# Early load of the second layer-norm rows into their own buffers, and a new interleaving of block 1's mix, layer norm and query with the late convolution projections

A Trainium2 kernel in raw Bass, reviewed for correctness before it was run.

## The reference

~~~python
import jax, jax.numpy as jnp
from jax import lax
import numpy as np
D_MODEL = 1024
BATCH = 1
SEQ = 512
DEPTH = 1
CONV_WIDTH = D_MODEL // 2
CONV_K = 3
GLA_HEADS = 4
GLA_DV = (D_MODEL // 2) // GLA_HEADS
GLA_DK = GLA_DV // 2
GLA_K = GLA_HEADS * GLA_DK
GLA_V = GLA_HEADS * GLA_DV
GLA_GATE_RANK = 16
GLA_TAU = 16.0
GLA_CHUNK = 64
MIX_WIDTH = CONV_WIDTH + GLA_V
IN_COLS = 3 * CONV_WIDTH + 2 * GLA_K + 2 * GLA_V + GLA_GATE_RANK
PEER_HEADS = 8
PEER_N_KEYS = 128
PEER_N_EXPERTS = PEER_N_KEYS * PEER_N_KEYS
PEER_TOPK = 16
PEER_QDIM = 256
PEER_HALF = PEER_QDIM // 2
PEER_BLOCK = 128
LN_EPS = 1e-5
RMS_EPS = 1e-6
kernel_name = "hybrid_conv_gla_peer_deepnorm_adaln"
def _layernorm(x, g, b):
    xf = x.astype(jnp.float32)
    mu = jnp.mean(xf, axis=-1, keepdims=True)
    var = jnp.mean(jnp.square(xf - mu), axis=-1, keepdims=True)
    return ((xf - mu) * lax.rsqrt(var + LN_EPS) * g.astype(jnp.float32)
            + b.astype(jnp.float32)).astype(x.dtype)
def _short_conv_mixer(gate_b, gate_c, hval, conv_w):
    u = gate_c * hval
    seq = u.shape[1]
    up = jnp.pad(u, ((0, 0), (CONV_K - 1, 0), (0, 0)))
    z = sum(conv_w[j] * up[:, j:j + seq] for j in range(CONV_K))
    return gate_b * z
def _gla_chunked(q, k, v, g):
    bsz, seq, nh, dk = q.shape
    dv = v.shape[-1]
    nc = seq // GLA_CHUNK
    def to_chunks(a):
        return a.reshape(bsz, nc, GLA_CHUNK, nh, a.shape[-1]).transpose(0, 3, 1, 2, 4)
    q, k, v, g = (to_chunks(a.astype(jnp.float32)) for a in (q, k, v, g))
    b = jnp.cumsum(g, axis=3)
    b_last = b[:, :, :, -1:, :]
    qe = q * jnp.exp(b)
    ke = k * jnp.exp(-b)
    kl = k * jnp.exp(b_last - b)
    causal = jnp.tril(jnp.ones((GLA_CHUNK, GLA_CHUNK), dtype=bool))
    attn = jnp.einsum('bhncd,bhnmd->bhncm', qe, ke)
    attn = jnp.where(causal, attn, 0.0)
    o_intra = jnp.einsum('bhncm,bhnme->bhnce', attn, v)
    kv = jnp.einsum('bhncd,bhnce->bhnde', kl, v)
    decay = jnp.exp(b_last[:, :, :, 0, :])
    def step(state, inp):
        kv_n, dec_n = inp
        return dec_n[..., None] * state + kv_n, state
    init = jnp.zeros((bsz, nh, dk, dv), jnp.float32)
    _, s_prev = lax.scan(step, init, (jnp.moveaxis(kv, 2, 0), jnp.moveaxis(decay, 2, 0)))
    s_prev = jnp.moveaxis(s_prev, 0, 2)
    o_inter = jnp.einsum('bhncd,bhnde->bhnce', qe, s_prev)
    o = o_intra + o_inter
    return o.transpose(0, 2, 3, 1, 4).reshape(bsz, seq, nh, dv)
def _peer(h, peer_wq, peer_subkeys, peer_u, peer_v):
    bsz, seq, dm = h.shape
    ntok = bsz * seq
    t = h.reshape(ntok, dm)
    q = (t @ peer_wq).reshape(ntok, PEER_HEADS, 2, PEER_HALF)
    s = jnp.einsum('thpd,hpnd->thpn', q.astype(jnp.float32), peer_subkeys.astype(jnp.float32))
    s1, i1 = lax.top_k(s[:, :, 0], PEER_TOPK)
    s2, i2 = lax.top_k(s[:, :, 1], PEER_TOPK)
    cand = (s1[..., :, None] + s2[..., None, :]).reshape(ntok, PEER_HEADS, PEER_TOPK * PEER_TOPK)
    cidx = (i1[..., :, None] * PEER_N_KEYS + i2[..., None, :]).reshape(ntok, PEER_HEADS, PEER_TOPK * PEER_TOPK)
    top, pos = lax.top_k(cand, PEER_TOPK)
    idx = jnp.take_along_axis(cidx, pos, axis=-1)
    gate = jax.nn.softmax(top, axis=-1).astype(h.dtype)
    nb = ntok // PEER_BLOCK
    def block(args):
        tb, ib, gb = args
        u = peer_u[ib]
        a = jax.nn.gelu(jnp.einsum('thkd,td->thk', u, tb), approximate=False)
        vv = peer_v[ib]
        return jnp.einsum('thk,thkd->td', gb * a, vv)
    out = lax.map(block, (t.reshape(nb, PEER_BLOCK, dm),
                          idx.reshape(nb, PEER_BLOCK, PEER_HEADS, PEER_TOPK),
                          gate.reshape(nb, PEER_BLOCK, PEER_HEADS, PEER_TOPK)))
    return out.reshape(bsz, seq, dm)
def setup_inputs(seed: int = 0) -> dict:
    key = jax.random.key(seed)
    ks = jax.random.split(key, 20)
    beta = (8.0 * DEPTH) ** -0.25
    f32 = jnp.float32
    nrm = lambda k, shape, s: (jax.random.normal(k, shape, f32) * s)
    return {
        "x": nrm(ks[0], (BATCH, SEQ, D_MODEL), 1.0),
        "c": nrm(ks[1], (BATCH, D_MODEL), 1.0),
        "w_mod": nrm(ks[2], (D_MODEL, 6 * D_MODEL), 0.5 * D_MODEL ** -0.5),
        "b_mod": nrm(ks[3], (6 * D_MODEL,), 0.02),
        "w_in": nrm(ks[4], (D_MODEL, IN_COLS), D_MODEL ** -0.5),
        "conv_w": nrm(ks[5], (CONV_K, CONV_WIDTH), CONV_K ** -0.5),
        "gla_gate_up": nrm(ks[6], (GLA_GATE_RANK, GLA_K), GLA_GATE_RANK ** -0.5),
        "gla_gate_bias": nrm(ks[7], (GLA_K,), 0.1),
        "gla_norm_g": 1.0 + nrm(ks[8], (GLA_V,), 0.02),
        "w_out": nrm(ks[9], (MIX_WIDTH, D_MODEL), beta * MIX_WIDTH ** -0.5),
        "ln1_g": 1.0 + nrm(ks[10], (D_MODEL,), 0.02),
        "ln1_b": nrm(ks[11], (D_MODEL,), 0.02),
        "peer_wq": nrm(ks[12], (D_MODEL, PEER_HEADS * PEER_QDIM), D_MODEL ** -0.5),
        "peer_subkeys": nrm(ks[13], (PEER_HEADS, 2, PEER_N_KEYS, PEER_HALF), PEER_HALF ** -0.5),
        "peer_u": nrm(ks[14], (PEER_N_EXPERTS, D_MODEL), D_MODEL ** -0.5),
        "peer_v": nrm(ks[15], (PEER_N_EXPERTS, D_MODEL), beta),
        "ln2_g": 1.0 + nrm(ks[16], (D_MODEL,), 0.02),
        "ln2_b": nrm(ks[17], (D_MODEL,), 0.02),
    }
def reference(x, c, w_mod, b_mod, w_in, conv_w, gla_gate_up, gla_gate_bias, gla_norm_g,
              w_out, ln1_g, ln1_b, peer_wq, peer_subkeys, peer_u, peer_v, ln2_g, ln2_b):
    alpha = (2.0 * DEPTH) ** 0.25
    bsz, seq, _ = x.shape
    for _layer in range(DEPTH):
        mod = jax.nn.silu(c) @ w_mod + b_mod
        shift1, scale1, gate1, shift2, scale2, gate2 = (m[:, None, :] for m in jnp.split(mod, 6, axis=-1))
        h = x * (1.0 + scale1) + shift1
        proj = h @ w_in
        offs = np.cumsum([CONV_WIDTH, CONV_WIDTH, CONV_WIDTH, GLA_K, GLA_K, GLA_V, GLA_V]).tolist()
        cb, cc, ch, q, k, v, r, glr = jnp.split(proj, offs, axis=-1)
        y_conv = _short_conv_mixer(cb, cc, ch, conv_w)
        log_a = jax.nn.log_sigmoid((glr @ gla_gate_up + gla_gate_bias).astype(jnp.float32)) / GLA_TAU
        o = _gla_chunked(q.reshape(bsz, seq, GLA_HEADS, GLA_DK) * (GLA_DK ** -0.5),
                         k.reshape(bsz, seq, GLA_HEADS, GLA_DK),
                         v.reshape(bsz, seq, GLA_HEADS, GLA_DV),
                         log_a.reshape(bsz, seq, GLA_HEADS, GLA_DK))
        o = o * lax.rsqrt(jnp.mean(jnp.square(o), axis=-1, keepdims=True) + RMS_EPS)
        o = o.reshape(bsz, seq, GLA_V) * gla_norm_g.astype(jnp.float32)
        y_gla = (o * jax.nn.silu(r.astype(jnp.float32))).astype(x.dtype)
        y_mix = jnp.concatenate([y_conv, y_gla], axis=-1) @ w_out
        x = _layernorm(alpha * x + (1.0 + gate1) * y_mix, ln1_g, ln1_b)
        h2 = x * (1.0 + scale2) + shift2
        y_ffn = _peer(h2, peer_wq, peer_subkeys, peer_u, peer_v)
        x = _layernorm(alpha * x + (1.0 + gate2) * y_ffn, ln2_g, ln2_b)
    return x
_drawn_inputs = setup_inputs
def setup_inputs(seed=0):
    import zlib
    import numpy as np
    out = dict(_drawn_inputs(seed))
    spreads = {}
    factors = {'gla_norm_g': 3.039, 'ln2_g': 2.868, 'ln2_b': 2.874}
    for name, (base, spread) in spreads.items():
        noise = np.random.default_rng([zlib.crc32(name.encode()), seed]).standard_normal(out[name].shape)
        drawn = base * np.exp(spread * noise) if base else spread * noise
        out[name] = __import__('jax').numpy.asarray(drawn.astype(out[name].dtype))
    for name, factor in factors.items():
        out[name] = (out[name] * factor).astype(out[name].dtype)
    return out
~~~

## The kernel before

This version passed the check below.

Parts that the change does not touch are left out, as marked.

~~~python
from contextlib import ExitStack
import concourse.bass as bass
from concourse import mybir
F32 = mybir.dt.float32
U32 = mybir.dt.uint32
ALU = mybir.AluOpType
ACT = mybir.ActivationFunctionType
P = 128
LN_EPS = 1e-5
RMS_EPS = 1e-6
GLA_TAU = 16.0
CHUNK = 64
TOPK = 16
RING = 8
STEP = 2
LOWEST = -3.0e38
def build(nc, x, c, w_mod, b_mod, w_in, conv_w, gla_gate_up, gla_gate_bias, gla_norm_g, w_out,
          ln1_g, ln1_b, peer_wq, peer_subkeys, peer_u, peer_v, ln2_g, ln2_b, out):
    _, SEQ, D = x.shape
    KC = D // P
    NB = SEQ // P
    CW = conv_w.shape[1]
    CC = CW // P
    RANK, GK = gla_gate_up.shape
    GV = gla_norm_g.shape[0]
    GH = GV // P
    GP = GK // P
    DK = GK // GH
    NCH = SEQ // CHUNK
    HEADS, _, NKEYS, HALF = peer_subkeys.shape
    QD = 2 * HALF
    NG = HEADS * NB
    ALPHA = 2.0 ** 0.25
    assert NB == 4 and HALF == P and NKEYS == P
    ctx = ExitStack()
    with ctx:
        def sb(name, shape, dt=F32):
            return ctx.enter_context(nc.sbuf_tensor(name, shape, dt))
        def psum(name):
            return ctx.enter_context(nc.psum_tensor(name, [P, 1024], F32))
        def sem(name):
            return ctx.enter_context(nc.semaphore(name))
        u_ring = sb("u_ring", [P, RING, D])
        v_ring = sb("v_ring", [P, RING, D])
        x_sb = sb("x_sb", [P, NB, D])
        hT = sb("hT", [P, KC, SEQ])
        h2 = sb("h2", [P, NB, D])
        mixT = sb("mixT", [P, KC, SEQ])
        rows = sb("rows", [P, 6 * D])
        mid = sb("mid", [P, 6656])
        gx = sb("gx", [P, 3 * 1024])
        wq_sb = sb("wq_sb", [P, KC, QD])
        misc = sb("misc", [P, 2 * SEQ])
        ident = sb("ident", [P, P])
        ones = sb("ones", [P, P])
        causal = sb("causal", [P, P])
        prow = sb("prow", [32, P])
        pcol = sb("pcol", [P, 32])
        siluc = sb("siluc", [P, KC])
        modc = sb("modc", [P, 2 * KC])
        gate_up = sb("gate_up", [RANK, GK])
        w_ring = u_ring[:, :, :].rearrange("p a b -> p (a b)").rearrange("p (s k c) -> p s k c", s=4, k=KC)
        m_ring = v_ring[:, :, :].rearrange("p a b -> p (a b)").rearrange("p (s c) -> p s c", s=4)
        wout = v_ring
        h2f = h2[:, :, :].rearrange("p a b -> p (a b)")
        cgate = h2f[:, 0:CC * SEQ].rearrange("p (c t) -> p c t", c=CC)
        uconv = h2f[:, CC * SEQ:2 * CC * SEQ].rearrange("p (c t) -> p c t", c=CC)
        q_ = mid[:, 0:1024].rearrange("p (c t) -> p c t", c=GP)
        k_ = mid[:, 1024:2048].rearrange("p (c t) -> p c t", c=GP)
        v_ = mid[:, 2048:4096].rearrange("p (b e) -> p b e", b=NB)
        r_ = mid[:, 4096:6144].rearrange("p (h t) -> p h t", h=GH)
        glr = mid[0:RANK, 6144:6656]
        gx0, gx1, gx2 = (gx[:, 1024 * i:1024 * (i + 1)] for i in range(3))
        restart = misc[:, SEQ:2 * SEQ]
        attn = misc[:, :].rearrange("p (i b t) -> p i b t", i=2, b=NB)
        wqf = wq_sb[:, :, :].rearrange("p k c -> p (k c)")
        klT = wqf[:, 0:1024].rearrange("p (c b d) -> p c b d", c=GP, b=NB)
        state = [wqf[:, o:o + (NCH - 1) * P].rearrange("p (n e) -> p n e", e=P) for o in (1024, 0)]
        sq = gx1.rearrange("p (i t) -> p i t", i=2)
        rms = gx2.rearrange("p (i t) -> p i t", i=2)
        diag = mid[:, 0:2048].rearrange("p (s t) -> p s t", s=TOPK)
        ln_ts = [mid[:, 2048:3072], mid[:, 5120:6144]]
        fold_tmp = mixT[:, KC - 2:KC, :].rearrange("p k t -> p (k t)")
        qT = mid[:, 4096:5120].rearrange("p (a t) -> p a t", a=2)
        sk_sb = misc[:, 0:2 * HALF].rearrange("p (a n) -> p a n", a=2)
        skT = misc[:, 2 * HALF:4 * HALF].rearrange("p (a n) -> p a n", a=2)
        yacc = mixT[:, :, :].rearrange("p a b -> p (a b)").rearrange("p (b d) -> p b d", b=NB)
        at = [0]
        def small(shape, dt=F32):
            n = 1
            for s in shape:
                n *= s
            v = gx[:, at[0]:at[0] + n]
            at[0] += n
            if dt is not F32:
                v = v.bitcast(dt)
            if len(shape) == 2:
                v = v.rearrange("p (a b) -> p a b", a=shape[0])
            if len(shape) == 3:
                v = v.rearrange("p (a b c) -> p a b c", a=shape[0], b=shape[1])
            return v
        rest = small([2, NKEYS])
        best = small([2, TOPK])
        besti = small([2, TOPK], U32)
        bestf = small([2, TOPK])
        cand = small([TOPK, TOPK])
        cand2 = small([TOPK, TOPK])
        pos = small([TOPK], U32)
        part = small([TOPK, 2], U32)
        partf = small([TOPK, 2])
        pick = small([TOPK, 2, TOPK])
        keys = small([TOPK, 2])
        top = small([2, TOPK])
        ntop = small([2, 1])
        expo = small([2, TOPK])
        esum = small([2, 1])
        rsum = small([1])
        dots = small([2, TOPK])
        act_ = small([2, TOPK])
        coef = small([2, TOPK])
        stats = small([2, 6])
        mv = small([2])
        std = small([1])
        rstd = small([1])
        seq16 = sb("seq16", [P, TOPK])
        idx = sb("idx", [P, NB, TOPK], U32)
        mod_cols = rows[:, 0:2 * D]
        lng, lnb = rows[:, 0:D], rows[:, D:2 * D]
        gate1, shift2, scale2, gate2 = (rows[:, D * i:D * (i + 1)] for i in (2, 3, 4, 5))
        pa, pb, pc, pd = psum("pa"), psum("pb"), psum("pc"), psum("pd")
        bank = [t[:, 512 * i:512 * (i + 1)] for t in (pa, pb, pc, pd) for i in range(2)]
        yps = [pa, pb]
        sps = [pd[:, 512 * i:512 * i + 256].rearrange("p (a n) -> p a n", a=2) for i in range(2)]
        s_par = sem("params_landed")
        s_bmod = sem("b_mod_landed")
        s_x = sem("x_landed")
        s_m = [sem(f"w_mod_landed{i}") for i in range(4)]
        s_w = [sem(f"w_in_landed{i}") for i in range(4)]
        s_lnr = sem("ln_rows_landed")
        s_ln2r = sem("ln2_rows_landed")
        s_wo = sem("w_out_landed")
        s_wq = sem("wq_landed")
        s_u = [sem(f"u_landed{i}") for i in range(RING)]
        s_v = [sem(f"v_landed{i}") for i in range(RING)]
        s_out = sem("out_stored")
        s_const = sem("constants_made")
        s_zero = sem("rows_zeroed")
        s_colps = sem("param_columns_in_psum")
        s_col = sem("param_columns_ready")
        s_xt = sem("x_transposed")
        s_xte = sem("x_transposes_copied")
        s_mu = sem("w_mod_tile_used")
        s_mc = sem("mod_columns_in_psum")
        s_mce = sem("mod_columns_ready")
        s_h = sem("hT_ready")
        s_job = sem("projection_in_psum")
        s_ja = sem("projection_copied_by_scalar")
        s_jv = sem("projection_read_by_vector")
        s_rb = sem("mod_rows_in_psum")
        s_rbe = sem("mod_rows_ready")
        s_z = sem("gate_in_psum")
        s_gs = sem("gate_step_of_scalar")
        s_gv = sem("gate_step_of_vector")
        s_klp = sem("klT_in_psum")
        s_klt = sem("klT_ready")
        s_kv = sem("kv_in_psum")
        s_st = sem("state_ready")
        s_at = sem("scores_of_attention_in_psum")
        s_am = sem("attention_masked")
        s_o = sem("o_in_psum")
        s_sq = sem("o_squared")
        s_ms = sem("mean_square_in_psum")
        s_msv = sem("mean_square_read")
        s_rt = sem("rms_root_ready")
        s_mix = sem("mix_ready")
        s_wg = sem("w_out_rows_gated")
        s_fold = sem("h2_rows_folded")
        s_x1g = sem("x1_product_ready")
        s_x1 = sem("x1_ready")
        s_wop = sem("w_out_product_in_psum")
        s_lv = sem("ln_variance_ready")
# ... lines 182 to 200 left out
        s_yr = sem("y_read")
        s_fin = sem("result_ready")
        WT = 256
        tiles = [12, 6, 7, 8, 9, 10, 11, 2, 4, 0, 3, 5, 1]
        q_tile, k_tile, v_tile, r_tile, g_tile = 6, 7, 8, 10, 12
        HALF_SEQ = SEQ // 2
# ... lines 207 to 238 left out
        MT = 3 * KC
# ... lines 240 to 246 left out
        @block.sync
        def _(sp):
            sp.dma_start(prow[0:8, :], c.rearrange("a (k p) -> (a k) p", p=P)).then_inc(s_par, 16)
            sp.dma_start(prow[8:10, :], gla_gate_bias.rearrange("(k p) -> k p", p=P)).then_inc(s_par, 16)
            sp.dma_start(prow[10:14, :], gla_norm_g.rearrange("(k p) -> k p", p=P)).then_inc(s_par, 16)
            sp.dma_start(prow[14:26, :], conv_w.rearrange("j (k p) -> (j k) p", p=P)).then_inc(s_par, 16)
            def load_mod(i):
                k, col = mod_tile(i)
                if i >= 4:
                    sp.wait_ge(s_mu, i - 3)
                sp.dma_start(m_ring[:, i % 4, :], w_mod[k * P:(k + 1) * P, col:col + 2 * D]).then_inc(s_m[i % 4], 16)
            def load_win(n):
                if n >= 4:
                    sp.wait_ge(s_job, last_job[n - 4] + 1)
                col = WT * tiles[n]
                width = min(WT, w_in.shape[1] - col)
                sp.dma_start(w_ring[:, w_slot(n), :, 0:width],
                             w_in[:, col:col + width].rearrange("(k p) c -> p k c", p=P)).then_inc(s_w[w_slot(n)], 16)
            for i in range(4):
                load_mod(i)
            sp.wait_ge(s_zero, 1)
            sp.dma_start(rows[0:1, :], b_mod.rearrange("(a n) -> a n", a=1)).then_inc(s_bmod, 16)
            sp.dma_start(x_sb[:, :, :], x[0].rearrange("(b p) d -> p b d", p=P)).then_inc(s_x, 16)
            for i in range(4, KC):
                load_mod(i)
            sp.dma_start(gate_up[:, :], gla_gate_up).then_inc(s_wq, 16)
            for n in range(4):
                load_win(n)
            i = KC
            for n in range(4, len(tiles)):
                for _ in range(6 if n == 4 else 4):
                    if i < MT:
                        load_mod(i)
                        i += 1
                load_win(n)
                if n == 7:
                    sp.wait_ge(s_mce, 2)
                    sp.dma_start(lng, ln1_g.partition_broadcast(P)).then_inc(s_lnr, 16)
                    sp.dma_start(lnb, ln1_b.partition_broadcast(P)).then_inc(s_lnr, 16)
                if n == 9:
                    sp.wait_ge(s_mu, MT)
                    sp.dma_start(wout[:, :, :], w_out.rearrange("(k p) n -> p k n", p=P)).then_inc(s_wo, 16)
            sp.wait_ge(s_o, GH)
            sp.dma_start(wq_sb[:, :, :], peer_wq[:, 0:QD].rearrange("(k p) c -> p k c", p=P)).then_inc(s_wq, 16)
            sp.dma_start(sk_sb, peer_subkeys[0].rearrange("a n d -> n a d")).then_inc(s_wq, 16)
            sp.wait_ge(s_qe, NB)
            with sp.Fori(1, HEADS) as h:
                sp.wait_ge(s_ske, h)
                sp.dma_start(wq_sb[:, :, :], peer_wq[:, bass.ds(h * QD, QD)].rearrange("(k p) c -> p k c", p=P)).then_inc(s_wq, 16)
                sp.dma_start(sk_sb, peer_subkeys[bass.ds(h, 1)].rearrange("o a n d -> n (o a) d")).then_inc(s_wq, 16)
            sp.wait_ge(s_x1, NB)
            sp.dma_start(lng, ln2_g.partition_broadcast(P)).then_inc(s_ln2r, 16)
            sp.dma_start(lnb, ln2_b.partition_broadcast(P)).then_inc(s_ln2r, 16)
            for b in range(NB):
                for half in range(2):
                    cols = slice(D // 2 * half, D // 2 * (half + 1))
                    sp.wait_ge(s_fin, 2 * b + half + 1)
                    sp.dma_start(out[0, b * P:(b + 1) * P, cols], x_sb[:, b, cols]).then_inc(s_out, 16)
            sp.wait_ge(s_out, 16 * 2 * NB)
        @block.gpsimd
        def _(pool):
            nc.gpsimd.memset(rows[:, :], 0.0).then_inc(s_zero, 1)
            nc.gpsimd.memset(ident[:, :], 0.0)
            nc.gpsimd.memset(ones[:, :], 1.0)
            nc.gpsimd.memset(causal[:, :], 1.0)
            nc.gpsimd.memset(restart, 1.0)
            nc.gpsimd.iota(seq16[:, :], [[1, TOPK]], base=0, channel_multiplier=0,
                           allow_small_or_imprecise_dtypes=True)
            pool.drain()
            nc.gpsimd.affine_select(out=ident[:, :], in_=ident[:, :], compare_op=ALU.not_equal, fill=1.0,
                                    base=0, pattern=[[-1, P]], channel_multiplier=1)
            nc.gpsimd.affine_select(out=causal[:, :], in_=causal[:, :], compare_op=ALU.is_ge, fill=0.0,
                                    base=0, pattern=[[1, P]], channel_multiplier=-1)
            nc.gpsimd.memset(restart.rearrange("p (n t) -> p n t", t=CHUNK)[:, :, 0:1], 0.0)
            pool.drain()
            nc.gpsimd.memset(causal[0:CHUNK, CHUNK:P], 0.0).then_inc(s_const, 1)
            def gather(ring, table, idx_col, landed):
                pool.indirect_dma_start(ring, None, table[:, :],
                                        bass.IndirectOffsetOnAxis(ap=idx_col, axis=0)).then_inc(landed, 16)
            def gather_u(b, s):
                gather(u_ring[:, s % RING, :], peer_u, idx[:, b, s:s + 1], s_u[s % RING])
            def gather_v(b, s):
                gather(v_ring[:, s % RING, :], peer_v, idx[:, b, s:s + 1], s_v[s % RING])
            def x1(b, half):
                if half == 0:
                    pool.wait_ge(s_h2, b + 1)
                    nc.gpsimd.tensor_tensor(x_sb[:, b, :], x_sb[:, b, :], lng, ALU.mult).then_inc(s_x1g, 1)
                else:
                    pool.wait_ge(s_x1g, b + 1)
                    nc.gpsimd.tensor_tensor(x_sb[:, b, :], x_sb[:, b, :], lnb, ALU.add).then_inc(s_x1, 1)
            def slot(h, b, g, u=True, v=True, x1_blocks=()):
                if u:
                    pool.wait_ge(s_idx, g + 1)
                    pool.nop(nofuse=True)
                for s in range(TOPK):
                    if g is 0 and s < RING and s % 2 == 0:
                        pool.wait_ge(s_job, used_up(s // 2))
                        pool.nop(nofuse=True)
# ... lines 345 to 356 left out
            def times(dst, a, b):
                return nc.gpsimd.tensor_tensor(dst, a, b, ALU.mult)
            def plus(dst, a, b):
                return nc.gpsimd.tensor_tensor(dst, a, b, ALU.add)
            pool.wait_ge(s_rbe, 6)
            pool.wait_ge(s_lnr, 32)
            times(fold_tmp, lnb, scale2)
            pool.drain()
            plus(shift2, shift2, fold_tmp)
            times(scale2, scale2, lng).then_inc(s_fold, 1)
            pool.wait_ge(s_wo, 16)
            for k in range(KC):
                times(wout[:, k, :], wout[:, k, :], gate1).then_inc(s_wg, 1)
            slot(0, 0, 0, v=False)
            pool.wait_ge(s_idx, 2)
# ... lines 372 to 397 left out
        def _(act):
# ... lines 399 to 492 left out
            def turned(b):
                act.wait_ge(s_tp, b + 1)
                copy(hT[:, :, b * P:(b + 1) * P],
                     pc[:, :].rearrange("p (k t) -> p k t", k=KC)).then_inc(s_tpe, 1)
            def query(b):
                act.wait_ge(s_qp, b + 1)
                copy(qT[:, :, b * P:(b + 1) * P],
# ... lines 500 to 526 left out
            copy_job(n_first + 2)
            query(0)
            copy_job(n_first + 3)
            softmax_top(0, 0)
            ln_root(2)
            turned(1)
            query(1)
            softmax_top(1, 1)
            gelu(0, 0)
            diagonals(0, 0)
            ln_root(3)
            turned(2)
            query(2)
            ln_root(4)
            turned(3)
            query(3)
            mod_rows(range(6, 8))
            for b in range(1, NB):
# ... lines 545 to 558 left out
        def _(dve):
            dve.wait_ge(s_col, 1)
            dve.wait_ge(s_bmod, 16)
            for i in range(MT):
# ... lines 563 to 565 left out
                nc.vector.scalar_tensor_tensor(out=acc, in0=m_ring[:, i % 4, :], scalar=siluc[:, k:k + 1],
                                               in1=acc, op0=ALU.mult, op1=ALU.add).then_inc(s_mu, 1)
                dve.drain()
            dve.wait_ge(s_gs, 1)
            nc.vector.scalar_tensor_tensor(out=gx0, in0=gx0, scalar=0.0, in1=gx1, op0=ALU.min, op1=ALU.subtract)
            dve.drain()
            for i in range(GP):
                last = nc.vector.tensor_tensor_scan(gx1[:, SEQ * i:SEQ * (i + 1)], restart,
                                                    gx0[:, SEQ * i:SEQ * (i + 1)], 0.0, ALU.mult, ALU.add)
            last.then_inc(s_gv, 1)
            dve.drain()
# ... lines 577 to 581 left out
            dve.wait_ge(s_gs, 2)
            qf, kf = mid[:, 0:1024], mid[:, 1024:2048]
            nc.vector.scalar_tensor_tensor(out=qf, in0=qf, scalar=float(DK) ** -0.5, in1=gx0,
                                           op0=ALU.mult, op1=ALU.mult)
            dve.wait_ge(s_gs, 3)
            nc.vector.tensor_tensor(gx2, kf, gx2, ALU.mult).then_inc(s_gv, 1)
            dve.wait_ge(s_gs, 4)
            dve.drain()
            nc.vector.tensor_tensor(kf, kf, gx1, ALU.mult).then_inc(s_gv, 1)
            def conv_job(j):
                _, kind, i, _, lo, hi = jobs[j]
                dve.wait_ge(s_job, j + 1)
                src = bank[job_bank[j]][:, 0:hi - lo]
                if kind == "ch":
                    at_cc = next(m for m, job in enumerate(jobs) if job[1:3] == ("cc", i) and job[4] == lo)
                    dve.wait_ge(s_ja, read_by[at_cc][1])
                    nc.vector.tensor_tensor(uconv[:, i, lo:hi], src, cgate[:, i, lo:hi], ALU.mult).then_inc(s_jv, 1)
                    return
                y = mixT[:, i, :]
                tap = [pcol[:, 14 + CC * t + i:15 + CC * t + i] for t in range(3)]
                dve.drain()
                nc.vector.tensor_scalar(y[:, lo:hi], uconv[:, i, lo:hi], tap[2], None, ALU.mult)
                dve.drain()
                for back in (1, 2):
                    at = max(lo, back)
                    nc.vector.scalar_tensor_tensor(out=y[:, at:hi], in0=uconv[:, i, at - back:hi - back],
                                                   scalar=tap[2 - back], in1=y[:, at:hi],
                                                   op0=ALU.mult, op1=ALU.add)
                    dve.drain()
                nc.vector.tensor_tensor(y[:, lo:hi], y[:, lo:hi], src, ALU.mult).then_inc(s_jv, 1)
            ebt = gx0.rearrange("p (c t) -> p c t", c=GP)
            def states(i):
# ... lines 614 to 617 left out
                for n in range(1, NCH - 1):
                    last = nc.vector.scalar_tensor_tensor(
                        out=state[i][:, n, :], in0=state[i][:, n - 1, :],
                        scalar=ebt[:, i, CHUNK * n + CHUNK - 1:CHUNK * (n + 1)], in1=kv[:, n // 2, n % 2, :],
                        op0=ALU.mult, op1=ALU.add)
                    dve.drain() if n < NCH - 2 else last.then_inc(s_st, 1)
            def mask(hd):
# ... lines 625 to 630 left out
            def normalise(hd):
                dve.wait_ge(s_ms, hd + 1)
                nc.vector.tensor_scalar(rms[:, hd % 2, :], bank[2 + hd % 2], 1.0 / P, RMS_EPS,
                                        ALU.mult, ALU.add).then_inc(s_msv, 1)
                dve.wait_ge(s_rt, hd + 1)
                nc.vector.reciprocal(rms[:, hd % 2, :], rms[:, hd % 2, :])
                dve.drain()
                y = mixT[:, CC + hd, :]
                nc.vector.tensor_tensor(y, bank[4 + hd % 2], rms[:, hd % 2, :], ALU.mult)
                dve.drain()
                nc.vector.scalar_tensor_tensor(out=y, in0=y, scalar=pcol[:, 10 + hd:11 + hd], in1=r_[:, hd, :],
                                               op0=ALU.mult, op1=ALU.mult).then_inc(s_mix, 1)
            conv = n_attn
            states(0)
# ... lines 645 to 661 left out
            conv_job(conv + 11)
            def standardise(n, ln_t, dst):
                for i in range(2):
                    nc.vector.bn_stats(stats[:, i, :], ln_t[:, 512 * i:512 * (i + 1)])
                dve.drain()
                nc.vector.bn_aggr(mv, stats)
                dve.drain()
                nc.vector.tensor_scalar(mv[:, 1:2], mv[:, 1:2], LN_EPS, None, ALU.add).then_inc(s_lv, 1)
                dve.wait_ge(s_ls, n)
                nc.vector.reciprocal(rstd, std)
                dve.drain()
                nc.vector.tensor_scalar(dst, ln_t, mv[:, 0:1], rstd, ALU.subtract, ALU.mult)
                dve.drain()
            def add_x(b):
                dve.wait_ge(s_wop, b + 1)
                nc.vector.scalar_tensor_tensor(out=ln_ts[b % 2], in0=x_sb[:, b, :], scalar=ALPHA,
                                               in1=mix_ps(b)[:, :],
                                               op0=ALU.mult, op1=ALU.add).then_inc(s_lnz, 1)
                dve.drain()
            def front(b):
                standardise(b + 1, ln_ts[b % 2], x_sb[:, b, :])
                nc.vector.tensor_tensor(h2[:, b, :], x_sb[:, b, :], scale2, ALU.mult)
                dve.drain()
                nc.vector.tensor_tensor(h2[:, b, :], h2[:, b, :], shift2, ALU.add).then_inc(s_h2, 1)
                dve.drain()
            def top16(values, best_, where, rest_):
# ... lines 688 to 697 left out
            def select(g, b):
# ... lines 699 to 705 left out
                nc.vector.tensor_tensor(cand, best[:, 0, :].unsqueeze(2).to_broadcast((P, TOPK, TOPK)),
                                        best[:, 1, :].unsqueeze(1).to_broadcast((P, TOPK, TOPK)), ALU.add)
                nc.vector.tensor_copy(bestf, besti)
                dve.drain()
                top16(cand.rearrange("p a b -> p (a b)"), top[:, par, :], pos, cand2.rearrange("p a b -> p (a b)"))
                nc.vector.tensor_scalar(ntop[:, par, :], top[:, par, 0:1], -1.0, None, ALU.mult).then_inc(s_top, 1)
                dve.drain()
                nc.vector.tensor_scalar(part[:, :, 0], pos, 4, None, ALU.logical_shift_right)
# ... lines 714 to 720 left out
                dve.drain()
                nc.vector.tensor_tensor(pick, pick, bestf.unsqueeze(1).to_broadcast(whole), ALU.mult)
                dve.drain()
                nc.vector.tensor_reduce(keys, pick, mybir.AxisListType.X, ALU.add)
                dve.drain()
                nc.vector.scalar_tensor_tensor(out=idx[:, b, :], in0=keys[:, :, 0], scalar=float(NKEYS),
                                               in1=keys[:, :, 1], op0=ALU.mult, op1=ALU.add).then_inc(s_idx, 1)
                dve.drain()
            def add_y(g, b, into_new):
                dve.wait_ge(s_vu, 16 * g + 16)
                y = yps[b % 2][:, :]
                if into_new:
                    nc.vector.tensor_copy(yacc[:, b, :], y).then_inc(s_yr, 1)
                else:
                    nc.vector.tensor_tensor(yacc[:, b, :], yacc[:, b, :], y, ALU.add).then_inc(s_yr, 1)
            def dot(b, g, s):
                dve.wait_ge(s_u[s % RING], 16 * (2 * g + s // RING + 1))
                row = u_ring[:, s % RING, :]
                nc.vector.tensor_tensor_reduce(out=row, in0=row, in1=h2[:, b, :], scale=1.0, scalar=0.0,
                                               op0=ALU.mult, op1=ALU.add,
                                               accum_out=dots[:, b % 2, s:s + 1]).then_inc(s_dot, 1)
            def weights(b, g):
                dve.wait_ge(s_exp, g + 1)
                nc.vector.reciprocal(rsum, esum[:, b % 2, :])
                dve.drain()
                dve.wait_ge(s_gel, g + 1)
                nc.vector.scalar_tensor_tensor(out=coef[:, b % 2, :], in0=act_[:, b % 2, :], scalar=rsum,
                                               in1=expo[:, b % 2, :], op0=ALU.mult, op1=ALU.mult).then_inc(s_coef, 1)
            def slot(h, b, g, more=True):
                if more:
                    select(g + 1, (b + 1) % NB)
                for s in range(TOPK):
                    dot(b, g, s)
                weights(b, g)
            def prepare(b):
                dve.wait_ge(s_x1, b + 1)
                dve.drain()
                nc.vector.tensor_tensor(ln_ts[b % 2], yacc[:, b, :], gate2, ALU.mult)
                dve.drain()
                nc.vector.scalar_tensor_tensor(out=ln_ts[b % 2], in0=x_sb[:, b, :], scalar=ALPHA, in1=ln_ts[b % 2],
                                               op0=ALU.mult, op1=ALU.add)
            def finish(g, b):
                ln_t = ln_ts[b % 2]
                dve.wait_ge(s_vu, 16 * g + 16)
                nc.vector.tensor_tensor(yacc[:, b, :], yps[b % 2][:, :], gate2, ALU.mult).then_inc(s_yr, 1)
                dve.drain()
                nc.vector.tensor_tensor(ln_t, ln_t, yacc[:, b, :], ALU.add)
                dve.drain()
                standardise(NB + b + 1, ln_t, ln_t)
                for half in range(2):
                    cols = slice(D // 2 * half, D // 2 * (half + 1))
                    nc.vector.tensor_tensor(ln_t[:, cols], ln_t[:, cols], lng[:, cols], ALU.mult)
                    dve.drain()
                    nc.vector.tensor_tensor(x_sb[:, b, cols], ln_t[:, cols], lnb[:, cols], ALU.add).then_inc(s_fin, 1)
            add_x(0)
            front(0)
            conv_job(n_first)
            conv_job(n_first + 1)
            select(0, 0)
            conv_job(n_first + 4)
            conv_job(n_first + 5)
            for s in range(RING // 2):
                dot(0, 0, s)
            add_x(1)
            front(1)
            conv_job(n_first + 6)
            conv_job(n_first + 7)
            for s in range(RING // 2, RING):
                dot(0, 0, s)
            select(1, 1)
            for s in range(RING, TOPK):
                dot(0, 0, s)
            weights(0, 0)
            for s in range(RING // 2):
                dot(1, 1, s)
            add_x(2)
            front(2)
            add_x(3)
            for s in range(RING // 2, RING):
                dot(1, 1, s)
            front(3)
            select(2, 2)
            for s in range(RING, TOPK):
                dot(1, 1, s)
            weights(1, 1)
            add_y(0, 0, True)
            for b in range(2, NB):
                slot(0, b, b)
                add_y(b - 1, b - 1, True)
            nc.vector.memset(yacc[:, NB - 1, :], 0.0)
            dve.drain()
            with dve.Fori(1, HEADS - 1) as h:
                for b in range(NB):
                    g = h * NB + b
                    slot(h, b, g)
                    add_y(g - 1, (b - 1) % NB, False)
            dve.wait_ge(s_ln2r, 32)
            dve.wait_ge(s_rbe, 8)
            for b in range(NB):
                g = NG - NB + b
                slot(HEADS - 1, b, g, more=b < NB - 1)
                if b == 0:
                    add_y(g - 1, NB - 1, False)
                else:
                    prepare(b - 1)
                    finish(g - 1, b - 1)
            prepare(NB - 1)
            finish(NG - 1, NB - 1)
        @block.tensor
        def _(pe):
            pe.wait_ge(s_const, 1)
            pe.wait_ge(s_par, 64)
            nc.tensor.transpose(bank[6][:, 0:26], prow[0:26, :], ident[0:26, 0:26]).then_inc(s_colps, 1)
            pe.wait_ge(s_x, 16)
            for k in range(KC):
                if k >= 2:
                    pe.wait_ge(s_xte, k - 1)
                for b in range(NB):
                    mm = nc.tensor.transpose(bank[4 + k % 2][:, b * P:(b + 1) * P], x_sb[:, b, k * P:(k + 1) * P],
                                             ident[:, :])
                mm.then_inc(s_xt, 1)
# ... lines 842 to 984 left out
            def subkeys(h):
# ... lines 986 to 988 left out
                mm.then_inc(s_skp, 1)
            def mix(b):
                if b == 1:
                    pe.wait_ge(s_ja, read_by[n_first + 3][1])
# ... lines 993 to 996 left out
                for half in range(2):
                    for n, k in enumerate([CC, CC + 1, CC + 2, 0, 1, CC + 3, 2, 3]):
                        if b == 0 and half == 0:
# ... lines 1000 to 1005 left out
                            if k == 2:
                                pe.wait_ge(s_jv, read_by[conv + 11][1])
                            pe.wait_ge(s_wg, k + 1)
                        mm = nc.tensor.matmul(mix_ps(b)[:, 512 * half:512 * (half + 1)], mixT[:, k, b * P:(b + 1) * P],
                                              wout[:, k, 512 * half:512 * (half + 1)], start=n == 0, stop=n == KC - 1)
                mm.then_inc(s_wop, 1)
            def turn(b):
                pe.wait_ge(s_h2, b + 1)
                if b > 0:
# ... lines 1015 to 1017 left out
                mm.then_inc(s_tp, 1)
            def query(b):
                pe.wait_ge(s_tpe, b + 1)
                for p in range(2):
                    for k in range(KC):
                        mm = nc.tensor.matmul(pc[:, 512 * p:512 * p + P], wq_sb[:, k, p * P:(p + 1) * P],
                                              hT[:, k, b * P:(b + 1) * P], start=k == 0, stop=k == KC - 1)
                mm.then_inc(s_qp, 1)
            def first_scores(b):
                pe.wait_ge(s_qe, b + 1)
                scores(b, b)
            def front(b):
                turn(b)
                query(b)
                first_scores(b)
            def next_query(h, p):
                if p == 0:
                    pe.wait_ge(s_wq, 16 * (2 * h + 3))
                    pe.wait_ge(s_ske, h)
                for k in range(KC):
                    mm = nc.tensor.matmul(pc[:, 512 * p:512 * (p + 1)], wq_sb[:, k, p * P:(p + 1) * P],
                                          hT[:, k, :], start=k == 0, stop=k == KC - 1)
                if p == 1:
                    mm.then_inc(s_qp, 1)
                    pe.wait_ge(s_qe, NB + h)
                    subkeys(h)
            def weigh(g, b, experts=range(TOPK)):
                if not (isinstance(g, int) and g < 2):
                    pe.wait_ge(s_yr, g - 1)
                for s in experts:
                    pe.wait_ge(s_diag, 16 * g + s + 1)
                    pe.wait_ge(s_v[s % RING], 16 * (2 * g + s // RING + 1))
                    for half in range(2):
                        mm = nc.tensor.matmul(yps[b % 2][:, 512 * half:512 * (half + 1)], diag[:, s, :],
                                              v_ring[:, s % RING, 512 * half:512 * (half + 1)],
                                              start=s == 0, stop=s == TOPK - 1)
                    mm.then_inc(s_vu, 1)
            mix(0)
            subkeys(0)
            project(n_first)
            project(n_first + 1)
            pe.wait_ge(s_ske, 1)
            turn(0)
            pe.wait_ge(s_lnz, 1)
            project(n_first + 2)
            query(0)
            project(n_first + 3)
            first_scores(0)
            project(n_first + 4)
            project(n_first + 5)
            mix(1)
            project(n_first + 6)
            project(n_first + 7)
            front(1)
            mix(2)
            mix(3)
            front(2)
            pe.wait_ge(s_lnz, NB)
            weigh(0, 0, range(RING))
            front(3)
            mod_rows(range(6, 8))
            weigh(0, 0, range(RING, TOPK))
            weigh(1, 1, range(RING))
            pe.wait_ge(s_rbe, 8)
            next_query(1, 0)
            next_query(1, 1)
            pe.wait_ge(s_ske, 2)
            scores(NB, 0)
            weigh(1, 1, range(RING, TOPK))
            scores(NB + 1, 1)
            weigh(2, 2)
            with pe.Fori(1, HEADS - 1) as h:
                for b in range(NB):
                    g = h * NB + b
                    if b == 2:
                        pe.wait_ge(s_ske, h + 2)
                    scores(g + 2, (b + 2) % NB)
                    weigh(g - 1, (b - 1) % NB)
                    if b < 2:
                        next_query(h + 1, b)
            for b in range(NB):
                g = NG - NB + b
                if b < 2:
                    scores(g + 2, b + 2)
                weigh(g - 1, (b - 1) % NB)
            weigh(NG - 1, NB - 1)
_INS = ["x", "c", "w_mod", "b_mod", "w_in", "conv_w", "gla_gate_up", "gla_gate_bias", "gla_norm_g", "w_out",
        "ln1_g", "ln1_b", "peer_wq", "peer_subkeys", "peer_u", "peer_v", "ln2_g", "ln2_b"]
def kernel(**inputs):
    import numpy as np
    import concourse.bacc as bacc
    from concourse.bass_utils import run_bass_kernel_spmd
    nc = bacc.Bacc("TRN2", target_bir_lowering=False, num_devices=1)
    arrays, args = {}, []
    for name in _INS:
        a = np.ascontiguousarray(inputs[name])
        arrays[f"in_{name}"] = a
        args.append(nc.dram_tensor(f"in_{name}", a.shape, mybir.dt.from_np(a.dtype), kind="ExternalInput").ap())
    args.append(nc.dram_tensor("out_0", inputs["x"].shape, F32, kind="ExternalOutput").ap())
# ... lines 1117 to 1120 left out
~~~

## The change

The change takes the second layer norm's gain and bias off the tail of the kernel. They get their own homes, a dead part of `mid` and the spent `gate1` row, so they can be loaded long before the last blocks need them. It also pulls block 1 forward: TensorE issues `mix(1)` before projections `n_first + 4` to `n_first + 7`, and VectorE normalises block 1 straight after `select(0, 0)`. The remaining projections then fill the gaps around `turn(1)`, `query(1)` and `first_scores(1)`, so the second selection starts sooner.

~~~diff
--- before.py
+++ after.py
@@ -80,8 +80,9 @@
         rms = gx2.rearrange("p (i t) -> p i t", i=2)
         diag = mid[:, 0:2048].rearrange("p (s t) -> p s t", s=TOPK)
         ln_ts = [mid[:, 2048:3072], mid[:, 5120:6144]]
         fold_tmp = mixT[:, KC - 2:KC, :].rearrange("p k t -> p (k t)")
+        ln2g = mid[:, 3072:4096]
         qT = mid[:, 4096:5120].rearrange("p (a t) -> p a t", a=2)
         sk_sb = misc[:, 0:2 * HALF].rearrange("p (a n) -> p a n", a=2)
         skT = misc[:, 2 * HALF:4 * HALF].rearrange("p (a n) -> p a n", a=2)
         yacc = mixT[:, :, :].rearrange("p a b -> p (a b)").rearrange("p (b d) -> p b d", b=NB)
@@ -126,8 +127,9 @@
         idx = sb("idx", [P, NB, TOPK], U32)
         mod_cols = rows[:, 0:2 * D]
         lng, lnb = rows[:, 0:D], rows[:, D:2 * D]
         gate1, shift2, scale2, gate2 = (rows[:, D * i:D * (i + 1)] for i in (2, 3, 4, 5))
+        ln2b = gate1
         pa, pb, pc, pd = psum("pa"), psum("pb"), psum("pc"), psum("pd")
         bank = [t[:, 512 * i:512 * (i + 1)] for t in (pa, pb, pc, pd) for i in range(2)]
         yps = [pa, pb]
         sps = [pd[:, 512 * i:512 * i + 256].rearrange("p (a n) -> p a n", a=2) for i in range(2)]
@@ -288,16 +290,16 @@
                     sp.dma_start(wout[:, :, :], w_out.rearrange("(k p) n -> p k n", p=P)).then_inc(s_wo, 16)
             sp.wait_ge(s_o, GH)
             sp.dma_start(wq_sb[:, :, :], peer_wq[:, 0:QD].rearrange("(k p) c -> p k c", p=P)).then_inc(s_wq, 16)
             sp.dma_start(sk_sb, peer_subkeys[0].rearrange("a n d -> n a d")).then_inc(s_wq, 16)
+            sp.dma_start(ln2g, ln2_g.partition_broadcast(P)).then_inc(s_ln2r, 16)
+            sp.wait_ge(s_wg, KC)
+            sp.dma_start(ln2b, ln2_b.partition_broadcast(P)).then_inc(s_ln2r, 16)
             sp.wait_ge(s_qe, NB)
             with sp.Fori(1, HEADS) as h:
                 sp.wait_ge(s_ske, h)
                 sp.dma_start(wq_sb[:, :, :], peer_wq[:, bass.ds(h * QD, QD)].rearrange("(k p) c -> p k c", p=P)).then_inc(s_wq, 16)
                 sp.dma_start(sk_sb, peer_subkeys[bass.ds(h, 1)].rearrange("o a n d -> n (o a) d")).then_inc(s_wq, 16)
-            sp.wait_ge(s_x1, NB)
-            sp.dma_start(lng, ln2_g.partition_broadcast(P)).then_inc(s_ln2r, 16)
-            sp.dma_start(lnb, ln2_b.partition_broadcast(P)).then_inc(s_ln2r, 16)
             for b in range(NB):
                 for half in range(2):
                     cols = slice(D // 2 * half, D // 2 * (half + 1))
                     sp.wait_ge(s_fin, 2 * b + half + 1)
@@ -768,28 +770,28 @@
                 dve.drain()
                 standardise(NB + b + 1, ln_t, ln_t)
                 for half in range(2):
                     cols = slice(D // 2 * half, D // 2 * (half + 1))
-                    nc.vector.tensor_tensor(ln_t[:, cols], ln_t[:, cols], lng[:, cols], ALU.mult)
+                    nc.vector.tensor_tensor(ln_t[:, cols], ln_t[:, cols], ln2g[:, cols], ALU.mult)
                     dve.drain()
-                    nc.vector.tensor_tensor(x_sb[:, b, cols], ln_t[:, cols], lnb[:, cols], ALU.add).then_inc(s_fin, 1)
+                    nc.vector.tensor_tensor(x_sb[:, b, cols], ln_t[:, cols], ln2b[:, cols], ALU.add).then_inc(s_fin, 1)
             add_x(0)
             front(0)
             conv_job(n_first)
             conv_job(n_first + 1)
             select(0, 0)
+            add_x(1)
+            front(1)
             conv_job(n_first + 4)
             conv_job(n_first + 5)
-            for s in range(RING // 2):
+            for s in range(4):
                 dot(0, 0, s)
-            add_x(1)
-            front(1)
             conv_job(n_first + 6)
             conv_job(n_first + 7)
-            for s in range(RING // 2, RING):
+            for s in range(4, 6):
                 dot(0, 0, s)
             select(1, 1)
-            for s in range(RING, TOPK):
+            for s in range(6, TOPK):
                 dot(0, 0, s)
             weights(0, 0)
             for s in range(RING // 2):
                 dot(1, 1, s)
@@ -1062,14 +1064,16 @@
             project(n_first + 2)
             query(0)
             project(n_first + 3)
             first_scores(0)
+            mix(1)
             project(n_first + 4)
             project(n_first + 5)
-            mix(1)
+            turn(1)
             project(n_first + 6)
+            query(1)
             project(n_first + 7)
-            front(1)
+            first_scores(1)
             mix(2)
             mix(3)
             front(2)
             pe.wait_ge(s_lnz, NB)
~~~

## The check

The check is the build for the chip, then a run in the instruction-level simulator with its race detector on. The run must end, and the outputs must be finite and agree with the reference within bounds. The ways it can end:

A. it passes
B. a data race: two accesses to the same memory (SBUF, PSUM or DRAM) that nothing orders, a PSUM bank conflict among them
C. a semaphore race: a wait that different increments can meet, or an increment or clear that is not ordered with a wait and can change what the wait sees
D. deadlock or hang: instructions wait on each other for ever, whether the build finds the cycle, the simulator stops, or the run times out
E. NaN or inf turns up in an output or on the way
F. wrong values: finite, but they differ from the reference by more than the check allows
G. a read of memory that was never written or still holds another tile's data, or an access out of bounds
H. the build refuses the kernel: no space, an operand or instruction that the hardware rules do not allow, or a check of the builder such as low-precision accumulation
I. the chip stops the program with an error

## The review, before the run

**`h2` against `cgate` and `uconv` (least trust).** These are views of the same bytes. `cgate = h2f[:, 0:CC * SEQ]` is elements 0..2047 and `uconv` is 2048..4095, with 512 per channel chunk. `h2[:, b, :]` is 1024·b to 1024·(b+1). So `h2[:, 0, :]` lies on `cgate` chunks 0 and 1, `h2[:, 1, :]` on `cgate` chunks 2 and 3, `h2[:, 2, :]` on `uconv` 0 and 1, and `h2[:, 3, :]` on `uconv` 2 and 3.

`front(1)` writes `h2[:, 1, :]` twice, which overwrites `cgate` chunks 2 and 3. The question is whether any later job reads those chunks.

- ScalarE runs `copy_job(n_first + 2)` and `copy_job(n_first + 3)`. At this stage only the "cc" kind is left to copy, and its destination is `cgate`.
- Their chunks must be 2 and 3. Chunks 0 and 1 were already under `front(0)` in the passing version.
- Each "cc" has a matching "ch" job on VectorE: `tensor_tensor(uconv[:, i, lo:hi], src, cgate[:, i, lo:hi], ALU.mult)`. It must follow its "cc", so it is among `n_first + 4` to `+ 7`. By the tile order 0, 3, 5, 1 it is `+ 4` and `+ 5`.

Before, VectorE ran `conv_job(n_first + 4)` and `(n_first + 5)` and only then `front(1)`. Now `add_x(1)`, `front(1)` come first. The "ch" jobs therefore multiply by block 1's modulated layer-norm output instead of the gate.

For chunks 2 and 3 and the late half, tokens 256..511, `uconv` is wrong. The "cb" jobs carry it into `mixT[:, 2:4, 256:512]`, then `mix(2)` and `mix(3)`. A quarter of the mixer's input channels is replaced by unrelated values of order one, for half the tokens. That moves x1, the PEER routing and the output far past rounding, while everything stays finite.

**Would it be reported as a race?** The overwrite is ordered. ScalarE's copies precede `mix(1)` through `pe.wait_ge(s_ja, read_by[n_first + 3][1])`. `mix(1)` precedes `add_x(1)` through `s_wop`. The write and the later reads are both on VectorE, and `front` ends in `dve.drain()`. A race detector has nothing to flag, and the bytes were written, so no uninitialised read either.

**`ln2g` in `mid[:, 3072:4096]`.** This was `v_` blocks 2 and 3. The load follows `sp.wait_ge(s_o, GH)`, after the last attention product. `diag`, `ln_ts` and `qT` avoid the range. Safe.

**`ln2b` on `gate1`.** Its visible reader is `times(wout[:, k, :], ..., gate1)`, KC increments of `s_wg`, and SP waits for KC. Its writer finished before `s_rbe` reached 6; the late `mod_rows(range(6, 8))` is `gate2`. Safe.

**`s_ln2r`.** Two loads of 16 against `wait_ge(s_ln2r, 32)`. `lng` and `lnb` now keep the first norm's rows, which `x1` needs. Safe.

**Deadlock.** The new SP wait depends on pool work fed by `s_rbe`, `s_lnr` and `s_wo`, all issued earlier. `turn(1)` needs `front(1)`, which needs `mix(1)` and `ln_root(2)`; none waits for `conv_job(n_first + 4)`. `project(n_first + 6)` follows `turn(1)`, and VectorE reaches `conv_job(n_first + 4)` without it. Dots 6 and 7 now follow `select(1, 1)`, which needs no gather. No cycle in the visible code.

**`hT`.** `turned(1)` writes columns 128..255, and the late projections read 256..511. No overlap.

**PSUM.** `mix(1)` waits on job `+ 3`'s copy, so it reuses that job's bank. `project(n_first + 4)` most likely uses the other pair, but `job_bank` and `mix_ps` are not shown. A conflict or a hidden wait inside `mix(1)` is the remaining doubt.

**`ln_ts[1]`, `stats`, `mv`, `std`.** The first was `r_`, dead by `mix(0)`. The statistics are serialised by `s_lv` and `s_ls`. Safe.

Chances: A 4%, B 5%, C 1%, D 4%, E 1%, F 83%, G 1%, H 1%, I 0%.

Forecast: F

## The result

The version gave wrong values.

~~~text
output 0 (1, 512, 1024): relative error 2.997e-01 (under 2e-2 is asked for); farthest at (0, 338, 867): -8.399147033691406 for 3.307429075241089
~~~

## The repair

A later version passed the same check. Against the failing version:

~~~diff
--- before.py
+++ after.py
@@ -773,30 +773,30 @@
                     cols = slice(D // 2 * half, D // 2 * (half + 1))
                     nc.vector.tensor_tensor(ln_t[:, cols], ln_t[:, cols], ln2g[:, cols], ALU.mult)
                     dve.drain()
                     nc.vector.tensor_tensor(x_sb[:, b, cols], ln_t[:, cols], ln2b[:, cols], ALU.add).then_inc(s_fin, 1)
             add_x(0)
             front(0)
             conv_job(n_first)
             conv_job(n_first + 1)
             select(0, 0)
+            conv_job(n_first + 4)
+            conv_job(n_first + 5)
+            for s in range(RING // 2):
+                dot(0, 0, s)
             add_x(1)
             front(1)
-            conv_job(n_first + 4)
-            conv_job(n_first + 5)
-            for s in range(4):
-                dot(0, 0, s)
             conv_job(n_first + 6)
             conv_job(n_first + 7)
-            for s in range(4, 6):
+            for s in range(RING // 2, RING):
                 dot(0, 0, s)
             select(1, 1)
-            for s in range(6, TOPK):
+            for s in range(RING, TOPK):
                 dot(0, 0, s)
             weights(0, 0)
             for s in range(RING // 2):
                 dot(1, 1, s)
             add_x(2)
             front(2)
             add_x(3)
             for s in range(RING // 2, RING):
                 dot(1, 1, s)
@@ -1059,26 +1059,24 @@
             project(n_first)
             project(n_first + 1)
             pe.wait_ge(s_ske, 1)
             turn(0)
             pe.wait_ge(s_lnz, 1)
             project(n_first + 2)
             query(0)
             project(n_first + 3)
             first_scores(0)
-            mix(1)
             project(n_first + 4)
             project(n_first + 5)
-            turn(1)
+            mix(1)
             project(n_first + 6)
-            query(1)
             project(n_first + 7)
-            first_scores(1)
+            front(1)
             mix(2)
             mix(3)
             front(2)
             pe.wait_ge(s_lnz, NB)
             weigh(0, 0, range(RING))
             front(3)
             mod_rows(range(6, 8))
             weigh(0, 0, range(RING, TOPK))
             weigh(1, 1, range(RING))
~~~

## Which parts matter

Each of these was run through the same check:

- only the part of the repair at lines 782 to 793 (from `add_x(1)`) of the failing version: passed the check
- only the part of the repair at lines 1068 to 1075 (from `mix(1)`) of the failing version: gave wrong values, as before

## Why

**The shared bytes.** `cgate`, `uconv` and `h2` are views of one buffer through `h2f`. `cgate` holds elements 0 to 2047, in four channel chunks of 512 tokens. `h2[:, 1, :]` holds elements 1024 to 2047, which are exactly `cgate` chunks 2 and 3. So `front(1)`, which writes `h2[:, 1, :]` twice, may run only after the last reader of those two chunks.

**The last reader.** The projection tiles are 256 columns wide and end with 0, 3, 5, 1. In the split of `proj`, tile 3 is the second half of "cc", tile 5 of "ch" and tile 1 of "cb", all for channel chunks 2 and 3. The last eight jobs match this order. ScalarE copies `n_first + 2` and `+ 3` into `cgate`, VectorE multiplies `+ 4` and `+ 5` by it, and `+ 6` and `+ 7` are the final products. The job table is left out, so these kinds are inferred from the tile order and from which engine takes each job.

**Order in the failing version.**

1. ScalarE copies the gate into `cgate` chunks 2 and 3.
2. TensorE runs `mix(1)`, after waiting on `read_by[n_first + 3][1]`.
3. VectorE runs `add_x(1)` and `front(1)`. The gate is now replaced by the modulated rows of block 1.
4. VectorE runs `conv_job(n_first + 4)` and `+ 5`, which execute `nc.vector.tensor_tensor(uconv[:, i, lo:hi], src, cgate[:, i, lo:hi], ALU.mult)`.

The wait in front of that multiply, `dve.wait_ge(s_ja, read_by[at_cc][1])`, says that the copy was made. It does not say that the copy is still there.

If these jobs cover tokens 256 to 511, `cgate[:, 2, 256:512]` is `h2[:, 1, 256:512]` and `cgate[:, 3, 256:512]` is `h2[:, 1, 768:1024]`. The wrong `uconv` passes through the taps into `mixT` chunks 2 and 3 and then into `mix(2)` and `mix(3)`. All values stay finite. The printed worst element is at token 338, inside that range, and the relative error is 2.997e-01 against a bound of 2e-2.

The race detector had nothing to report here: the overwrite follows the copy through semaphores, and the later read is on the same engine as the overwrite, with `front` ending in a drain.

**What the repair does.** The VectorE part puts `conv_job(n_first + 4)` and `conv_job(n_first + 5)` back in front of `add_x(1)` and `front(1)`. The gate is then read before its bytes are reused. That part alone passed, and it cures the fault, since the check compares values.

The TensorE part, which moves `mix(1)` and rejoins `turn(1)`, `query(1)` and `first_scores(1)` as `front(1)`, has nothing to do with it. Alone it gave wrong values as before. The run with only the VectorE part also shows that the new TensorE order passes. The early loads of `ln2g` and `ln2b` are kept in the passing version, so they are not at fault.

**Not settled.** The VectorE part also regroups the `dot` calls around `select(1, 1)`. That was not run apart from the move of the conv jobs, and no line shown connects it to the fault. Moving only the two conv jobs ahead of `add_x(1)` is the smallest repair the code supports: not run. How far tokens below 256 were affected is not printed.

## On a chip

Yes, a chip would also give wrong values. VectorE's own program overwrites the gate in SBUF and then reads it, in an order held by semaphores and drains, so nothing here depends on the simulator. This rests on the code; nothing shown was run on a chip.

## The review in hindsight

The forecast was right, and for the right cause. The deciding step was to turn the views into element ranges: `h2[:, 1, :]` lies on `cgate` chunks 2 and 3. It then asked whether any job that reads those chunks had been moved behind `front(1)`. The kinds of jobs `+ 4` and `+ 5` were recovered from the tile order 0, 3, 5, 1, although the job table is left out.

The review also said correctly why no race would be reported: the copy, the overwrite and the read are all ordered, only in the wrong order.

Its open doubt was PSUM under the new TensorE order, because `job_bank` and `mix_ps` are left out. The run that changed only the VectorE order closes that doubt: the new TensorE order passed the check. The clearances of `ln2g`, `ln2b` and `s_ln2r` hold too, since the passing version keeps those lines. No real flaw appears.

## What to carry to other kernels

When steps of one engine are reordered, write out the element range of every view that shares a buffer, and for each step moved earlier find the last reader of the bytes it writes. A wait that a value was produced does not protect it from being overwritten before it is read. A race detector stays silent when the overwrite and the read are ordered the wrong way round, as here, and only the comparison with the reference showed it. When a change reorders several engines, running each part of the repair alone can show which order matters: here the VectorE order alone decided the result. Engines still wait on each other, so the orders also have to be checked together.
